# A change to a kernel

A Trainium2 kernel in raw Bass for eight cores. Each change is traced through the code before it is run; then its result is given, and at the end why.

## The inputs

From the reference program:

~~~python
D_MODEL = 2048
BATCH = 8
SEQ = 2048
DEPTH = 1
CHUNK = 64
SUB_CHUNK = 16
N_SUB = CHUNK // SUB_CHUNK
A_HEADS = 8
A_HEAD_DIM = 128
A_WIDTH = A_HEADS * A_HEAD_DIM
B_HEADS = 4
B_KEY_DIM = 128
B_VAL_DIM = 256
B_KEY_WIDTH = B_HEADS * B_KEY_DIM
B_VAL_WIDTH = B_HEADS * B_VAL_DIM
GK_RANK = 16
GATE_LOGIT_NORMALIZER = 16.0
IN_WIDTH = 4 * A_WIDTH + 2 * B_KEY_WIDTH + 2 * B_VAL_WIDTH + GK_RANK + 2 * D_MODEL
FFN_HIDDEN = -(-(8 * D_MODEL) // (3 * 256)) * 256
N_MOD = 6
EPS = 1e-6
kernel_name = "hgrn2_gla_parallel_hybrid_adaln"
def setup_inputs(seed: int = 0) -> dict:
    key = jax.random.key(seed)
    ks = jax.random.split(key, 20)
    D, L = D_MODEL, DEPTH
    def nrm(k, shape, s):
        return jax.random.normal(k, shape, jnp.float32) * s
    return {
        "x": nrm(ks[0], (BATCH, SEQ, D), 1.0),
        "c": nrm(ks[1], (BATCH, D), 1.0),
        "w_ada": nrm(ks[2], (L, D, N_MOD * D), 0.5 * D ** -0.5),
        "b_ada": nrm(ks[3], (L, N_MOD * D), 0.01),
        "norm1_w": 1.0 + nrm(ks[4], (L, D), 0.02),
        "w_in": nrm(ks[5], (L, D, IN_WIDTH), D ** -0.5),
        "w_gk2": nrm(ks[6], (L, GK_RANK, B_KEY_WIDTH), GK_RANK ** -0.5),
        "b_gk2": nrm(ks[7], (L, B_KEY_WIDTH), 0.01),
        "lb_param": nrm(ks[8], (L + 1, A_WIDTH), 0.5),
        "a_norm_w": 1.0 + nrm(ks[9], (L, A_HEAD_DIM), 0.02),
        "b_norm_w": 1.0 + nrm(ks[10], (L, B_VAL_DIM), 0.02),
        "w_up_a": nrm(ks[11], (L, A_WIDTH, D), A_WIDTH ** -0.5),
        "w_up_b": nrm(ks[12], (L, B_VAL_WIDTH, D), B_VAL_WIDTH ** -0.5),
        "w_o": nrm(ks[13], (L, D, D), D ** -0.5),
        "norm2_w": 1.0 + nrm(ks[14], (L, D), 0.02),
        "w_ffn_in": nrm(ks[15], (L, D, 2 * FFN_HIDDEN), D ** -0.5),
        "w_ffn_out": nrm(ks[16], (L, FFN_HIDDEN, D), FFN_HIDDEN ** -0.5),
        "final_norm_w": 1.0 + nrm(ks[17], (D,), 0.02),
    }
~~~

## The kernel

This version passes the check below. Parts that the changes do not touch are left out, as marked.

~~~python
import numpy as np
import concourse.bass as bass
import concourse.mybir as mybir
from concourse.bass_utils import run_bass_kernel_spmd
from contextlib import ExitStack
F32 = mybir.dt.float32
BF16 = mybir.dt.bfloat16
AF = mybir.ActivationFunctionType
ALU = mybir.AluOpType
D = 2048
T = 2048
ST = 1024
NST = T // ST
KC = 16
EPS = 1e-6
UNIT = 512
EPOCH = 30000
NSLOT = 7
SM_BADA = 0
SM_N1 = 96
SM_N2 = 112
SM_NF = 128
SM_LB0 = 144
SM_LB1 = 152
SM_ANW = 160
SM_BNW = 161
SM_BGK = 163
SM_CT = 167
NSM = 183
class Sem:
    def __init__(self, h):
        self.h = h
        self.count = 0
class Tl:
    def __init__(self, base, name, off, ncols, dtype, parts=128, p0=0):
# ... lines 36 to 49 left out
        self.keys = tuple((name, u) for u in range(off // UNIT, (off + size - 1) // UNIT + 1))
    def cols(self, lo, hi, p0=None, parts=None):
        p0 = self.p0 if p0 is None else p0
        parts = self.parts if parts is None else parts
        return Tl(self.base, self.name, self.off + lo * self.esz, hi - lo, self.dtype, parts, p0)
class Tracker:
    def __init__(self, nc, es):
        self.nc = nc
        self.es = es
        self.eng = {'pe': nc.tensor, 'act': nc.scalar, 'dve': nc.vector, 'pool': nc.gpsimd, 'sp': nc.sync}
        self.cnt = {e: 0 for e in self.eng}
        self.esems = {e: [] for e in self.eng}
        self.known = {e: {} for e in self.eng}
        self.lastw = {}
        self.readers = {}
        self.nsem = 0
        self.ninst = 0
    def newsem(self, name):
        self.nsem += 1
        return Sem(self.es.enter_context(self.nc.semaphore(f"{name}_{self.nsem}")))
    def _cursem(self, e):
        ep = self.cnt[e] // EPOCH
        while len(self.esems[e]) <= ep:
            self.esems[e].append(self.newsem(f"e_{e}"))
        return self.esems[e][ep]
    def _wait(self, e, sem, val):
        if self.known[e].get(sem, 0) < val:
            self.eng[e].wait_ge(sem.h, val)
            self.known[e][sem] = val
            self.ninst += 1
    def op(self, e, fns, reads=(), writes=(), dsem=None):
        if not isinstance(fns, (list, tuple)):
            fns = [fns]
        deps = {}
        def add(ev):
            s, v = ev
            if deps.get(s, 0) < v:
                deps[s] = v
        for t in reads:
            for k in t.keys:
                w = self.lastw.get(k)
                if w:
                    add(w)
        for t in writes:
            for k in t.keys:
                w = self.lastw.get(k)
                if w:
                    add(w)
                for ev in self.readers.get(k, {}).items():
                    add(ev)
        own = self._cursem(e) if dsem is None else None
        for s, v in deps.items():
            if e == 'pe' and s in self.esems['pe']:
                continue
            self._wait(e, s, v)
        if dsem is not None and dsem.count > 0:
            self._wait(e, dsem, dsem.count)
        ins = None
        for fn in fns:
            ins = fn(self.eng[e])
            self.ninst += 1
        if dsem is None:
            self.cnt[e] += 1
            local = (self.cnt[e] - 1) % EPOCH + 1
            ins.then_inc(own.h, 1)
            ev = (own, local)
        else:
            dsem.count += 16
            ins.then_inc(dsem.h, 16)
            ev = (dsem, dsem.count)
        for t in reads:
            for k in t.keys:
                r = self.readers.setdefault(k, {})
                if r.get(ev[0], 0) < ev[1]:
                    r[ev[0]] = ev[1]
        for t in writes:
            for k in t.keys:
                self.lastw[k] = ev
                self.readers[k] = {}
        return ev
    def finish(self):
        pass
class _Stop(Exception):
    pass
def build_nc(dbg=None, stop_after=None):
    nc = bass.Bass("TRN2", target_bir_lowering=False)
    def din(name, shape):
        return nc.dram_tensor(name, list(shape), F32, kind="ExternalInput").ap()
# ... lines 138 to 149 left out
    outT = nc.dram_tensor("outT", [16, 128, T], F32, kind="ExternalOutput").ap()
    scr_d = nc.dram_tensor("scr", [96 * 128], F32, kind="Internal").ap()
    dbg_out = {}
    if dbg:
        for nm, ncols in dbg.items():
            dbg_out[nm] = nc.dram_tensor("dbg_" + nm, [128, ncols], F32, kind="ExternalOutput").ap()
    with ExitStack() as es:
        tr = Tracker(nc, es)
        KB = 1024
        R1b = es.enter_context(nc.sbuf_tensor("R1", [128, 64 * KB // 4], F32))
        R23b = es.enter_context(nc.sbuf_tensor("R23", [128, 92 * KB // 4], F32))
        WRb = es.enter_context(nc.sbuf_tensor("WR", [128, NSLOT * 4 * KB // 4], F32))
        CSb = es.enter_context(nc.sbuf_tensor("CS", [128, 47 * KB // 8], F32))
        PBb = es.enter_context(nc.psum_tensor("PB", [128, 4096], F32))
        class PsT(Tl):
            def __init__(self, base, name, off, ncols, dtype, parts=128, p0=0):
                self.base, self.name, self.off, self.ncols, self.dtype = base, name, off, ncols, dtype
                self.parts, self.p0 = parts, p0
                self.esz = 2 if dtype == BF16 else 4
                lo = off // self.esz
                self.ap = base[p0:p0 + parts, lo:lo + ncols]
                size = ncols * self.esz
                self.keys = tuple((name, u) for u in range(off // UNIT, (off + size - 1) // UNIT + 1))
            def cols(self, lo, hi, p0=None, parts=None):
                p0 = self.p0 if p0 is None else p0
                parts = self.parts if parts is None else parts
                return PsT(self.base, self.name, self.off + lo * self.esz, hi - lo, self.dtype, parts, p0)
        pd = [PsT(PBb, "PB", i * 4096, 1024, F32) for i in range(2)]
# ... lines 178 to 181 left out
        po = PsT(PBb, "PB", 14336, 512, F32)
        pq = PsT(PBb, "PB", 8192, 1024, F32)
        pr = PsT(PBb, "PB", 12288, 1024, F32)
        def r1(off, n, dt):
            return Tl(R1b, "R1", off, n, dt)
        def r23(off, n, dt, parts=128):
            return Tl(R23b, "R23", off, n, dt, parts)
        def cs(off, n, dt, parts=128):
            return Tl(CSb, "CS", off, n, dt, parts)
# ... lines 191 to 193 left out
        ident = cs(o, 128, BF16); o += 256
        ones = cs(o, 128, BF16); o += 256
        smalls = cs(o, NSM, F32); o += 768
        mod = cs(o, 96, F32); o += 384
# ... lines 198 to 212 left out
        assert o <= 17 * KB + 512
        def sm(c0, n=1):
            return smalls.cols(c0, c0 + n)
        hT = [r1(kc * 2048, 1024, BF16) for kc in range(16)]
        yT = [r1(32 * KB + c * 2048, 1024, BF16) for c in range(16)]
        xres = [r23(58 * KB + fc * 4096, 1024, F32) if fc < 8 else r1(32 * KB + (fc - 8) * 4096, 1024, F32) for fc in range(16)]
        mg = [r23(c * 2048, 1024, BF16) for c in range(16)]
        xall = [r23(fc * 4096, 1024, F32) for fc in range(16)]
# ... lines 221 to 225 left out
        esem = [tr.newsem("e") for _ in range(18)]
        osem = [tr.newsem("o") for _ in range(16)]
        wslot = [0]
        tsem = [tr.newsem("t") for _ in range(4)]
        tcount = [0]
        pdi = [0]
        bank = [PsT(PBb, "PB", i * 2048, 512, F32) for i in range(4)]
        def act(out, in_, func, bias=None, scale=None, reads=(), extra_w=()):
            kw = {}
            if bias is not None:
                kw['bias'] = bias.ap if isinstance(bias, Tl) else bias
            if scale is not None:
                kw['scale'] = scale.ap if isinstance(scale, Tl) else scale
            rd = [in_] + [x for x in (bias, scale) if isinstance(x, Tl)] + list(reads)
            tr.op('act', lambda e: e.activation(out=out.ap, in_=in_.ap, func=func, **kw), reads=rd, writes=[out])
        def tt(out, in0, in1, op, eng='dve'):
            tr.op(eng, lambda e: e.tensor_tensor(out=out.ap, in0=in0.ap, in1=in1.ap, op=op), reads=[in0, in1], writes=[out])
        def ts(out, in0, s1, s2, op0, op1):
            rd = [in0] + [x for x in (s1, s2) if isinstance(x, Tl)]
            a1_ = s1.ap if isinstance(s1, Tl) else s1
            a2_ = s2.ap if isinstance(s2, Tl) else s2
            tr.op('dve', lambda e: e.tensor_scalar(out=out.ap, in0=in0.ap, scalar1=a1_, scalar2=a2_, op0=op0, op1=op1),
                  reads=rd, writes=[out])
        def stt(out, in0, scalar, in1, op0, op1):
            rd = [in0, in1] + ([scalar] if isinstance(scalar, Tl) else [])
            sc = scalar.ap if isinstance(scalar, Tl) else scalar
            tr.op('dve', lambda e: e.scalar_tensor_tensor(out=out.ap, in0=in0.ap, scalar=sc, in1=in1.ap, op0=op0, op1=op1),
                  reads=rd, writes=[out])
        def dma(q, out, in_, sem, reads=(), writes=()):
            o_ap = out.ap if hasattr(out, 'keys') else out
            i_ap = in_.ap if hasattr(in_, 'keys') else in_
            tr.op(q, lambda e: e.dma_start(out=o_ap, in_=i_ap), reads=list(reads), writes=list(writes), dsem=sem)
        def wload(src, ncols):
            i = wslot[0] % NSLOT
            wslot[0] += 1
            t = Tl(WRb, "WR", i * 4096, ncols, BF16)
            full = Tl(WRb, "WR", i * 4096, 2048, BF16)
            dma('pool', t, src, wsem[i], writes=[full])
            return t
        def nextpd():
            pdi[0] += pdi[0] % 2
            p = pd[pdi[0] // 2 % 2]
            pdi[0] += 2
            return p
        def nextbank():
            p = bank[pdi[0] % 4]
            pdi[0] += 1
            return p
        def xload(fc, s_):
            i = wslot[0] % NSLOT
            wslot[0] += 1
            t = Tl(WRb, "WR", i * 4096, 1024, F32)
            dma('pool', t, xT[fc, :, s_ * ST:(s_ + 1) * ST], wsem[i], writes=[t])
            return t
        fine_next = [False]
        def dense(src, acts, ncols=128):
            nk = len(acts)
            w = wload(src, nk * ncols)
            p = nextpd()
            fine = fine_next[0]
            fine_next[0] = False
            for half in range(2):
                c0, c1 = half * 512, (half + 1) * 512
                if fine:
                    for kc in range(nk):
                        tr.op('pe', lambda e, kc=kc, c0=c0, c1=c1: e.matmul(
                            p.ap[0:ncols, c0:c1], w.ap[:, kc * ncols:(kc + 1) * ncols], acts[kc].ap[:, c0:c1],
                            start=(kc == 0), stop=(kc == nk - 1)),
                            reads=[w, acts[kc].cols(c0, c1)], writes=[p.cols(c0, c1)])
                    continue
                fns = [(lambda e, kc=kc: e.matmul(p.ap[0:ncols, c0:c1], w.ap[:, kc * ncols:(kc + 1) * ncols],
                                                  acts[kc].ap[:, c0:c1], start=(kc == 0), stop=(kc == nk - 1)))
                       for kc in range(nk)]
                tr.op('pe', fns, reads=[w] + [a.cols(c0, c1) for a in acts], writes=[p.cols(c0, c1)])
            return p
        def squares(xc, sq):
            act(sq, xc, AF.Square)
        def add_squares(sq, p, i, n=16):
            nc_ = sq.ncols
            for c0 in range(0, nc_, 512):
                tr.op('pe', lambda e, c0=c0: e.matmul(p.ap[:, c0:c0 + 512], ones.ap, sq.ap[:, c0:c0 + 512],
                                                      start=(i == 0), stop=(i == n - 1)),
                      reads=[ones, sq.cols(c0, c0 + 512)], writes=[p.cols(c0, c0 + 512)])
        def add_sum(acc, p, stop):
            for c0 in (0, 512):
                tr.op('pe', lambda e, c0=c0: e.matmul(p.ap[:, c0:c0 + 512], ones_f.ap, acc.ap[:, c0:c0 + 512], start=True, stop=stop),
                      reads=[ones_f, acc.cols(c0, c0 + 512)], writes=[p.cols(c0, c0 + 512)])
        def rsqrt_mean(dst, p):
            act(dst, p, AF.Ln, bias=EPS, scale=1.0 / D)
            act(dst, dst, AF.Exp, scale=-0.5)
        def half_tiles(ws, acts, hf, evac, fine=False):
            nk = len(acts)
            c0, c1 = hf * 512, hf * 512 + 512
            for i, w in enumerate(ws):
                p = nextbank()
                mm = [(lambda e, kc=kc, p=p, w=w: e.matmul(p.ap[:, 0:512], w.ap[:, kc * 128:(kc + 1) * 128], acts[kc].ap[:, c0:c1],
                                                           start=(kc == 0), stop=(kc == nk - 1)))
                      for kc in range(nk)]
                if fine and i == 0:
                    for kc in range(nk):
                        tr.op('pe', mm[kc], reads=[w, acts[kc].cols(c0, c1)], writes=[p])
                else:
                    tr.op('pe', mm, reads=[w] + [a.cols(c0, c1) for a in acts], writes=[p])
                evac(i, p)
        def debug_dump(nm, t):
            if nm in dbg_out:
                n = dbg_out[nm].shape[1]
                if t.dtype == BF16:
                    stg = r23(88 * KB, n, F32)
                    act(stg, t, AF.Copy)
                    t = stg
                dma('sp', dbg_out[nm][0:t.parts, 0:t.ncols], t, xsem[0], reads=[t])
        def chk(nm):
            if stop_after == nm:
                raise _Stop()
        try:
            for fc in range(16):
                dma('pool', xall[fc], xT[fc, :, 0:ST], esem[2 + fc], writes=[xall[fc]])
            dma('sp', smalls, smalls_d[:, :], osem[0], writes=[smalls])
            dma('sp', wgk2, wgk2_d[:, :], osem[1], writes=[wgk2])
            tr.op('dve', lambda e: e.memset(cm.ap, 1.0), writes=[cm])
            tr.op('dve', lambda e: e.memset(cm.ap.rearrange("p (c t) -> p c t", t=64)[:, :, 0:1], 0.0), writes=[cm])
            tr.op('dve', lambda e: e.memset(ones.ap, 1.0), writes=[ones])
            tr.op('dve', lambda e: e.memset(ones_f.ap, 1.0), writes=[ones_f])
            for t_ in persA + persB:
                tr.op('dve', lambda e, t_=t_: e.memset(t_.ap, 0.0), writes=[t_])
            tr.op('dve', lambda e: e.memset(condz.ap, 0.0), writes=[condz])
            tr.op('act', lambda e: e.activation(out=condz.ap.rearrange("p (k m) -> p k m", m=32)[:, :, 0:1],
                                                in_=sm(SM_CT, 16).ap.rearrange("p (k o) -> p k o", o=1), func=AF.Silu),
                  reads=[smalls], writes=[condz])
            tt(lbt, sm(SM_LB0, 8), sm(SM_LB1, 8), ALU.subtract)
            act(lb, lbt, AF.Sigmoid)
            act(omlb, lb, AF.Identity, bias=1.0, scale=-1.0)
            act(fsc, omlb, AF.Identity, scale=0.5)
            tt(fof, lb, fsc, ALU.add)
            act(nanw, sm(SM_ANW), AF.Identity, scale=-1.0)
            act(nbgk, sm(SM_BGK, 4), AF.Identity, scale=-1.0)
            sh1 = lambda fc: mod.cols(4 * (fc // 2) + 2 + fc % 2, 4 * (fc // 2) + 3 + fc % 2)
            gt1 = lambda fc: mod.cols(32 + fc, 33 + fc)
            sh2 = lambda fc: mod.cols(48 + fc, 49 + fc)
            gt2 = lambda fc: mod.cols(80 + fc, 81 + fc)
            sqringA = [r23(72 * KB, 1024, BF16), r23(74 * KB, 1024, BF16)]
            rsA = r23(76 * KB, 1024, F32)
            rowbuf = [cs(18 * KB, 512, F32), r23(84 * KB, 512, F32)]
            m128 = cs(20 * KB, 512, BF16)
            def ada_block(blk, p=None):
                p = nextpd() if p is None else p
                row = p.cols(0, 512)
                for kq in range(4):
                    w = wload(w_ada_d[blk * 4 + kq], 2048)
                    fns = [(lambda e, j=j, w=w, kq=kq: e.matmul(row.ap[32 * j:32 * j + 32, :],
# ... lines 377 to 379 left out
                           for j in range(4)]
                    tr.op('pe', fns, reads=[w, condz], writes=[row])
                rb = rowbuf[blk % 2 if blk < 8 else 0]
                act(rb, row, AF.Copy)
                def turn():
                    col = p.cols(512, 516)
                    fns = [(lambda e, j=j: e.matmul(p.ap[:, 512 + j:513 + j], rb.ap[:, j * 128:(j + 1) * 128], ones_f.ap[:, 0:1],
                                                    start=True, stop=True)) for j in range(4)]
                    tr.op('pe', fns, reads=[rb, ones_f], writes=[col])
                    tt(mod.cols(4 * blk, 4 * blk + 4), col, sm(SM_BADA + 4 * blk, 4), ALU.add)
                    if blk < 8:
                        stt(a1.cols(2 * blk, 2 * blk + 2), mod.cols(4 * blk, 4 * blk + 2), 1.0, sm(SM_N1 + 2 * blk, 2),
                            ALU.add, ALU.mult)
                    if blk == 19:
                        stt(a2, mod.cols(64, 80), 1.0, sm(SM_N2, 16), ALU.add, ALU.mult)
                return turn
            for i in range(16):
                squares(xall[i], sqringA[i % 2])
                add_squares(sqringA[i % 2], pq, i)
            rsqrt_mean(rsA, pq)
            early_w = [Tl(R1b, "R1", 32 * KB + i * 4096, 2048, BF16) for i in range(2)]
            early = [(pd[0], early_w[0]), (pd[1], early_w[1])]
            def gk_part(p, kc, c0):
                j = kc % 4
                tr.op('pe', lambda e: e.matmul(p.ap[32 * j:32 * j + 32, c0:c0 + 512], wgkl.ap[:, kc * 32:(kc + 1) * 32],
                                               hT[kc].ap[:, c0:c0 + 512], start=(kc < 4), stop=(kc >= 12), tile_position=(0, 32 * j)),
                      reads=[wgkl, hT[kc].cols(c0, c0 + 512)], writes=[p.cols(c0, c0 + 512)])
            def early_pair(b):
                for c0 in (0, 512):
                    for kc in (2 * b, 2 * b + 1):
                        gk_part(pq, kc, c0)
                for p, w in early:
                    for kc in (2 * b, 2 * b + 1):
                        for c0 in (0, 512):
                            tr.op('pe', lambda e, p=p, w=w, kc=kc, c0=c0: e.matmul(
                                p.ap[:, c0:c0 + 512], w.ap[:, kc * 128:(kc + 1) * 128], hT[kc].ap[:, c0:c0 + 512],
                                start=(kc == 0), stop=(kc == 15)),
                                reads=[w, hT[kc].cols(c0, c0 + 512)], writes=[p.cols(c0, c0 + 512)])
            for blk in range(8):
                turn = ada_block(blk, pr)
                if blk == 0:
                    dma('pool', wgkl, w_gkl_d[:, :], csem[2], writes=[wgkl])
                    for i in range(2):
                        dma('pool', early_w[i], w_in_d[40 + i], esem[i], writes=[early_w[i]])
                else:
                    early_pair(blk - 1)
                f0, f1 = 2 * blk, 2 * blk + 1
                for f in (f0, f1):
                    tt(xall[f], xall[f], rsA, ALU.mult)
                turn()
                act(hT[f0], xall[f0], AF.Identity, bias=sh1(f0), scale=a1.cols(f0, f0 + 1))
                ts(hT[f1], xall[f1], a1.cols(f1, f1 + 1), sh1(f1), ALU.mult, ALU.add)
            dma('pool', ident, cst_d[:, 0:128], csem[1], writes=[ident])
            dma('pool', m2, cst_d[:, 128:640], csem[0], writes=[m2])
            dma('pool', m128, cst_d[:, 640:1152], csem[2], writes=[m128])
            early_pair(7)
            ada_next = [8]
            turns = []
            def ada_step(p=None):
                if ada_next[0] < 24:
                    turns.append(ada_block(ada_next[0], p))
                    ada_next[0] += 1
            def ada_turn():
                while turns:
                    turns.pop(0)()
# ... lines 445 to 447 left out
            def mkset(base):
                S = BSet()
                t = [r23(base + i * 2048, 1024, BF16) for i in range(10)]
                S.B0, S.B1, S.B2 = t[0], t[1], t[2]
                S.B3 = [t[3], t[4]]
                S.B4 = [t[5], t[6]]
                S.B5 = t[7]
                S.B6 = [t[8], t[9]]
                S.B7 = r23(base + 20 * KB, 512, BF16)
                S.B8 = [r23(base + 21 * KB, 512, BF16), r23(base + 22 * KB, 512, BF16)]
                return S
# ... lines 459 to 469 left out
            def H(t, hf):
                return t.cols(hf * 512, hf * 512 + 512)
            def slots(src, acts, evac):
                nk = len(acts)
                w = wload(src, nk * 128)
                p = nextpd()
                fine = fine_next[0]
                fine_next[0] = False
                for half in range(2):
                    c0, c1 = half * 512, (half + 1) * 512
                    mm = [(lambda e, kc=kc, c0=c0, c1=c1: e.matmul(p.ap[:, c0:c1], w.ap[:, kc * 128:(kc + 1) * 128],
                                                                  acts[kc].ap[:, c0:c1], start=(kc == 0), stop=(kc == nk - 1)))
                          for kc in range(nk)]
                    if fine:
                        for kc in range(nk):
                            tr.op('pe', mm[kc], reads=[w, acts[kc].cols(c0, c1)], writes=[p.cols(c0, c1)])
                    else:
                        tr.op('pe', mm, reads=[w] + [a.cols(c0, c1) for a in acts], writes=[p.cols(c0, c1)])
                    evac(half, p.cols(c0, c1))
                    yield
            def transposes(src, dst):
                fns = [(lambda e, b=b: e.transpose(pt_bf[:, b * 128:(b + 1) * 128], src.ap[:, b * 128:(b + 1) * 128], ident.ap))
                       for b in range(8)]
                tr.op('pe', fns, reads=[src, ident], writes=[pt])
                tr.op('act', lambda e: e.activation(out=dst.ap, in_=pt_bf, func=AF.Copy), reads=[pt], writes=[dst])
            by_dma = [False]
            def turned(*pairs):
                if by_dma[0]:
                    for src, dst in pairs:
                        sem = tsem[tcount[0] % 4]
                        tcount[0] += 1
                        tr.op('sp', lambda e, src=src, dst=dst: e.dma_start_transpose(
                            out=dst.ap.rearrange("t (b c) -> t b c", c=128), in_=src.ap), reads=[src], writes=[dst], dsem=sem)
            def copy_act(dst, src):
                act(dst, src, AF.Copy)
            def copy_dve(dst, src):
                tr.op('dve', lambda e: e.tensor_copy(out=dst.ap, in_=src.ap), reads=[src], writes=[dst])
            def scan_h(dst, src):
                for hf in range(2):
                    d_, s_, c_ = H(dst, hf), H(src, hf), H(cm, hf)
                    tr.op('dve', lambda e, d_=d_, s_=s_, c_=c_: e.tensor_tensor_scan(
                        out=d_.ap, data0=c_.ap, data1=s_.ap, initial=0.0, op0=ALU.mult, op1=ALU.add),
                        reads=[c_, s_], writes=[d_])
            def kdec_and_ebl(S, hf, C=64):
                nch = 512 // C
                b1, b0, f3 = H(S.B1, hf), H(S.B0, hf), H(F3, hf)
                vv = lambda t: t.ap.rearrange("p (c t) -> p c t", t=C)
                tr.op('dve', lambda e: e.tensor_tensor(
                    out=vv(b1), in0=vv(b0), in1=vv(f3)[:, :, C - 1:C].broadcast_to([128, nch, C]), op=ALU.mult),
                    reads=[b0, f3], writes=[b1])
                eb = S.ebl.cols(hf * nch, hf * nch + nch)
                tr.op('dve', lambda e: e.tensor_copy(out=eb.ap.rearrange("p (c o) -> p c o", o=1),
                                                     in_=vv(f3)[:, :, C - 1:C]),
                      reads=[f3], writes=[eb])
            def cumsum128_fix(t):
                for hf in range(2):
                    th = H(t, hf)
                    v4 = th.ap.rearrange("p (b two t) -> p b two t", two=2, t=64)
                    tr.op('dve', lambda e, v4=v4: e.tensor_tensor(out=v4[:, :, 1, :], in0=v4[:, :, 1, :],
                                                                 in1=v4[:, :, 0, 63:64].broadcast_to([128, 4, 64]), op=ALU.add),
                          reads=[th], writes=[th])
            deferred = []
            def flush_deferred():
                while deferred:
                    deferred.pop(0)()
            class Tail:
                def __init__(self, S, dv, pers, nw, ychunks, C):
                    self.S, self.dv, self.pers, self.nw, self.ychunks, self.C = S, dv, pers, nw, ychunks, C
                    self.ne = dv // 128
                    self.by_dma = by_dma[0]
                    self.nch = 512 // C
                def T1(self):
                    transposes(self.S.B1, self.S.B5)
                def T3(self, ec):
                    transposes(self.S.B3[ec], self.S.B6[ec])
                def A(self, hf):
                    S = self.S
                    fns = [(lambda e, j=j, blk=4 * hf + j: e.matmul(pa.ap[:, j * 128:(j + 1) * 128],
                                                                    S.B0.ap[:, blk * 128:(blk + 1) * 128],
                                                                    S.B2.ap[:, blk * 128:(blk + 1) * 128], start=True, stop=True))
                           for j in range(4)]
                    tr.op('pe', fns, reads=[H(S.B0, hf), H(S.B2, hf)], writes=[pa])
                    tt(S.masked[hf], pa, m2 if self.C == 64 else m128, ALU.mult)
                def KV(self, hf):
                    S, dv, ne, nch, C = self.S, self.dv, self.ne, self.nch, self.C
# ... lines 555 to 557 left out
                    for ci in range(nch):
# ... lines 559 to 562 left out
                        else:
                            blk, p0, kp = c, 0, 128
                            bk, sl = (ps, po)[ci // 2], ci % 2
                        loc.append((ci, c, bk, sl))
                        for ec in range(ne):
                            fns.append(lambda e, sl=sl, ec=ec, blk=blk, p0=p0, kp=kp, bk=bk: e.matmul(
# ... lines 569 to 613 left out
                    def fin():
                        for ec in range(ne):
                            tt(t_t, o_sb[ec if ne > 1 else hf], rstd_t, ALU.mult)
                            stt(H(self.ychunks[ec], hf), t_t, self.nw.cols(ec, ec + 1), H(S.B4[ec], hf), ALU.mult, ALU.mult)
# ... lines 618 to 653 left out
            def gk_low():
                gk_done[0] = True
                p = nextpd()
                for c0 in (0, 512):
                    for kc in range(16):
                        gk_part(p, kc, c0)
                copy_act(gkl, p)
            def nothing():
                yield
                yield
            def frontB(h, S, pre=None):
                if h == 0 and not gk_done[0]:
                    gk_low()
# ... lines 667 to 675 left out
                for half in range(2):
                    c0, c1 = half * 512, (half + 1) * 512
                    tr.op('pe', lambda e, c0=c0, c1=c1: e.matmul(p.ap[:, c0:c1], wgk2.ap[:, h * 128:(h + 1) * 128],
                                                                 gkl.ap[:, c0:c1], start=True, stop=True),
                          reads=[wgk2, gkl], writes=[p.cols(c0, c1)])
                for hf in range(2):
                    act(H(F0, hf), H(p, hf), AF.Exp, bias=nbgk.cols(h, h + 1), scale=-1.0)
# ... lines 683 to 694 left out
                yield
                g = slots(w_in_d[36 + h], hT, lambda hf, p: tt(H(S.B0, hf), p, H(F4, hf), ALU.mult))
                for hf in range(2):
                    next(g)
# ... lines 699 to 701 left out
                turned((S.B3[0], S.B6[0]), (S.B3[1], S.B6[1]), (S.B1, S.B5))
                yield from slots(w_in_d[32 + h], hT, lambda hf, p: stt(H(S.B2, hf), p, 128.0 ** -0.5, H(F3, hf), ALU.mult, ALU.mult))
                yield from slots(w_in_d[48 + 2 * h], hT, lambda hf, p: act(H(S.B4[0], hf), p, AF.Silu))
                yield from slots(w_in_d[49 + 2 * h], hT, lambda hf, p: act(H(S.B4[1], hf), p, AF.Silu))
            def plan(tail, own, kind):
                n = {'A': 8, 'B': 12, 'C': 8}[kind]
                at = [[] for _ in range(n)]
                if tail is not None:
                    t = tail
                    if t.ne == 1:
# ... lines 712 to 719 left out
                elif kind == 'A':
                    at[6].append((own.T3, 0))
                elif kind == 'B':
                    at[8].append((own.T3, 0))
                    at[9].append((own.T3, 1))
                    at[10].append((own.T1,))
                return at
            def run_with(gen, at):
                for i, _ in enumerate(gen):
                    flush_deferred()
                    for st in (at[i] if i < len(at) else ()):
                        st[0](*st[1:])
            sqD = [r23(38 * KB, 1024, BF16), r23(40 * KB, 1024, BF16)]
            rsD = r23(42 * KB, 1024, F32)
            tmE = [r23(46 * KB + i * 2048, 512, F32) for i in range(4)]
            actT = [r23(Wb + j * 2048, 1024, BF16) for j in range(11)]
            sg = r23(54 * KB, 1024, F32)
            sqA, accA = r1(28 * KB, 1024, F32), r1(24 * KB, 1024, F32)
            sqG = [r23(0, 1024, BF16), r23(2 * KB, 1024, BF16)]
            sqGf, accG = [r23(4 * KB, 1024, F32), r23(8 * KB, 1024, F32)], r23(12 * KB, 1024, F32)
            sqDf, accD = [r23(38 * KB, 1024, F32), r23(54 * KB, 1024, F32)], r23(32 * KB, 1024, F32)
            h2 = mg
            def next_input(s_):
                def first(i):
                    xc = xload(i, s_)
                    if i > 1:
                        tt(accA, accA, sqA, ALU.add)
                    squares(xc, sqA if i else accA)
                for i in range(16):
                    first(i)
                    yield
                tt(accA, accA, sqA, ALU.add)
                yield
                add_sum(accA, pr, True)
                rsqrt_mean(pr, pr)
                yield
                for i in range(16):
                    xc = xload(i, s_)
                    tt(xc, xc, pr, ALU.mult)
                    act(hT[i], xc, AF.Identity, bias=sh1(i), scale=a1.cols(i, i + 1))
                    yield
            def pull(g):
                for _ in g:
                    return
            final_steps = []
            for s in range(NST):
                tok = slice(s * ST, (s + 1) * ST)
                heads = [('B', 0), ('A', 0), ('A', 1), ('B', 1), ('A', 2), ('A', 3), ('B', 2), ('A', 4), ('A', 5), ('B', 3), ('A', 6), ('A', 7)]
                tail = None
                for i, (kind, h) in enumerate(heads):
                    S = bsets[(i + 1) % 2]
# ... lines 771 to 774 left out
                    else:
                        own = Tail(S, 256, persB[h], sm(SM_BNW, 2), [yT[8 + 2 * h], yT[9 + 2 * h]], 128)
                        front = frontB(h, S, pd if s == 0 and i == 0 else None)
                    at = plan(tail, own, kind)
                    if s == 0 and i % 3 != 0:
                        at[0].append((ada_step,))
                        at[2].append((ada_turn,))
                    if i == 0:
                        for j, steps in enumerate(final_steps):
# ... lines 784 to 786 left out
                def sigs(fc):
                    return Fw[2 * (fc % 3)], Fw[2 * (fc % 3) + 1]
                def gateC(base, fc, dst):
                    p = []
                    for _ in slots(w_in_d[base + fc], hT, lambda hf, q: p.append(q)):
                        yield
                    act(dst, p[0].cols(0, 1024), AF.Sigmoid)
                def upC(src, ys, dst):
                    p = []
                    for _ in slots(src, ys, lambda hf, q: p.append(q)):
                        yield
                    tt(dst, p[0].cols(0, 1024), dst, ALU.mult)
                def phaseC_front(fc):
                    sa, sb = sigs(fc)
                    yield from gateC(56, fc, sa)
                    yield from gateC(72, fc, sb)
                def phaseC_back(fc):
                    sa, sb = sigs(fc)
                    for _ in upC(w_upb_d[fc], yT[8:16], sb):
                        pass
                    for _ in upC(w_upa_d[fc], yT[0:8], sa):
                        pass
                    tt(mg[fc], sa, sb, ALU.add)
                def two_fronts():
                    yield from phaseC_front(0)
                    yield from phaseC_front(1)
                def residual(fc):
                    dma('sp', xres[fc], xT[fc, :, tok], xsem[fc], writes=[xres[fc]])
                run_with(two_fronts(), plan(tail, None, 'C'))
                flush_deferred()
                for fc in range(8):
                    residual(fc)
                phaseC_back(0)
                for fc in range(2, 16):
                    for _ in phaseC_front(fc):
                        pass
                    if s == 0 and fc < 14:
                        ada_step(pr)
                    phaseC_back(fc - 1)
                    ada_turn()
                phaseC_back(15)
                for fc in range(8, 16):
                    residual(fc)
                fine_next[0] = True
                for fc in range(10):
                    p = dense(w_o_d[fc], mg)
                    stt(xres[fc], p, gt1(fc), xres[fc], ALU.mult, ALU.add)
                    squares(xres[fc], sqDf[fc % 2] if fc else accD)
                    if fc > 1:
                        tt(accD, accD, sqDf[(fc - 1) % 2], ALU.add)
                ws = [wload(w_o_d[fc], 2048) for fc in range(10, 16)]
                tt(accD, accD, sqDf[1], ALU.add)
                pend = [lambda: add_sum(accD, pq, False)]
                def evacD(hf):
                    def evac(i, p):
                        x_ = H(xres[10 + i], hf)
                        stt(x_, p, gt1(10 + i), x_, ALU.mult, ALU.add)
                        if pend:
                            pend.pop()()
                        sq = H(sqD[i % 2], hf)
                        squares(x_, sq)
                        pend.append(lambda: add_squares(sq, pq.cols(hf * 512, hf * 512 + 512), 10 + i))
                    return evac
                def norm2(hf):
                    rsqrt_mean(H(rsD, hf), pq.cols(hf * 512, hf * 512 + 512))
                    yield
                    for i in range(16):
                        tm = tmE[i % 4]
                        tt(tm, H(xres[i], hf), H(rsD, hf), ALU.mult)
                        act(H(h2[i], hf), tm, AF.Identity, bias=sh2(i), scale=a2.cols(i, i + 1))
                        yield
                def then(evac, gen, counts):
                    def both(i, p):
                        evac(i, p)
                        if i == 0 and pend and evac_last[0]:
                            pend.pop()()
                        for _ in range(counts[i]):
                            pull(gen)
                    return both
                evac_last = [False]
                half_tiles(ws, mg, 0, evacD(0))
                half_tiles(ws, mg, 1, then(evacD(1), norm2(0), [1, 3, 3, 3, 4, 4]))
                evac_last[0] = True
                ws = [wload(w_fi_d[(i % 2) * 44 + i // 2], 2048) for i in range(6)]
                def evacF(hf):
                    def evac(i, p):
                        if i % 2 == 0:
                            act(H(sg, hf), p, AF.Silu)
                        else:
                            tt(H(actT[i // 2], hf), p, H(sg, hf), ALU.mult)
                    return evac
                half_tiles(ws, h2, 0, then(evacF(0), norm2(1), [2, 4, 4, 4, 3, 0]), fine=True)
                half_tiles(ws, h2, 1, evacF(1), fine=True)
                ahead = next_input(s + 1) if s + 1 < NST else iter(())
                last, held = s + 1 == NST, []
                rsG = r23(16 * KB, 1024, F32) if last else F5
                for q in range(4):
                    for j in range(3 if q == 0 else 0, 11):
                        hc = q * 11 + j
                        p = dense(w_fi_d[hc], h2)
                        act(sg, p, AF.Silu)
                        p = dense(w_fi_d[44 + hc], h2)
                        tt(actT[j], p, sg, ALU.mult)
                        pull(ahead)
                        if last and q == 3 and j < 10:
                            w = Tl(R1b, "R1", j * 3072, 1408, BF16)
                            dma('pool', w, w_fo_d[j, :, 3 * 1408:4 * 1408], esem[2 + j], writes=[w])
                            held.append(w)
                    if last and q == 3:
                        break
                    for fc in range(16):
                        if fc == 0:
                            fine_next[0] = True
                        p = dense(w_fo_d[fc, :, q * 1408:(q + 1) * 1408], actT)
                        stt(xres[fc], p, gt2(fc), xres[fc], ALU.mult, ALU.add)
                        if q == 3:
                            squares(xres[fc], accG if fc == 0 else sqGf[fc % 2] if fc < 14 else sqG[fc % 2])
                            if 1 < fc < 15:
                                tt(accG, accG, sqGf[(fc - 1) % 2], ALU.add)
                            if fc == 15:
                                add_sum(accG, pq, False)
                                add_squares(sqG[0], pq, 14)
                        elif fc % 2:
                            pull(ahead)
                if last:
                    held += [wload(w_fo_d[fc, :, 3 * 1408:4 * 1408], 1408) for fc in range(10, 16)]
                    def finish(hf, fc):
                        x_ = H(xres[fc], hf)
                        stt(x_, x_, sm(SM_NF + fc), H(rsG, hf), ALU.mult, ALU.mult)
                        dma('sp', outT[fc, :, s * ST + hf * 512:s * ST + hf * 512 + 512], x_, osem[fc], reads=[x_])
                    def root(hf):
                        rsqrt_mean(H(rsG, hf), pq.cols(hf * 512, hf * 512 + 512))
                    def evacG(hf):
                        def evac(i, p):
                            x_ = H(xres[i], hf)
                            stt(x_, p, gt2(i), x_, ALU.mult, ALU.add)
                            if pend:
                                pend.pop()()
                            sq = H(sqG[i % 2], hf)
                            squares(x_, sq)
                            pend.append(lambda: add_squares(sq, pq.cols(hf * 512, hf * 512 + 512), i))
                            if hf == 1:
                                root(0) if i == 0 else finish(0, i - 1)
                        return evac
                    half_tiles(held, actT, 0, evacG(0), fine=True)
                    half_tiles(held, actT, 1, evacG(1))
                    finish(0, 15)
                    pend.pop()()
                    root(1)
                    for fc in range(16):
                        finish(1, fc)
                    break
                if s + 1 < NST:
                    gk_low()
                add_squares(sqG[1], pq, 15)
                rsqrt_mean(rsG, pq)
                def final(fc, tok=tok, rsG=rsG):
                    stt(xres[fc], xres[fc], sm(SM_NF + fc), rsG, ALU.mult, ALU.mult)
                    dma('sp', outT[fc, :, tok], xres[fc], osem[fc], reads=[xres[fc]])
                final_steps = [[(final, fc) for fc in fcs] for fcs in
                               ([0, 1], [2], [3, 4], [5], [6, 7], [12], [8, 9], [10], [11, 13], [14], [15])]
        except _Stop:
            pass
        for sx in xsem + osem:
            if sx.count > 0:
                tr._wait('sp', sx, sx.count)
        print("instructions:", tr.ninst, "sems:", tr.nsem, "pe:", tr.cnt['pe'], "act:", tr.cnt['act'], "dve:", tr.cnt['dve'])
    return nc
def _colchunks(W):
    K, N = W.shape
    return np.ascontiguousarray(W.reshape(K // 128, 128, N // 128, 128).transpose(2, 1, 0, 3)).reshape(N // 128, 128, (K // 128) * 128)
def _pcol(v):
    return np.ascontiguousarray(v.reshape(-1, 128).T)
def make_consts():
    ident = np.eye(128, dtype=np.float32)
    j = np.arange(128)[:, None]
    i = np.arange(128)[None, :]
    m2 = ((j // 64 == i // 64) & (j <= i)).astype(np.float32)
    m2t = np.tile(m2, (1, 4))
    m128t = np.tile((j <= i).astype(np.float32), (1, 4))
    return np.concatenate([ident, m2t, m128t], axis=1)
def prep_inputs(x, c, w_ada, b_ada, norm1_w, w_in, w_gk2, b_gk2, lb_param, a_norm_w, b_norm_w,
                w_up_a, w_up_b, w_o, norm2_w, w_ffn_in, w_ffn_out, final_norm_w):
    f = lambda a: np.asarray(a, dtype=np.float32)
    x, c = f(x), f(c)
    w_in0 = f(w_in)[0]
    w_in_ng = np.concatenate([w_in0[:, :7168], w_in0[:, 7184:]], axis=1)
    order = np.concatenate([np.concatenate([2048 + 256 * b + np.arange(256), 256 * b + np.arange(256)]) for b in range(8)]
                           + [np.arange(4096, 12288)])
    w_ada0, b_ada0 = f(w_ada)[0][:, order], f(b_ada)[0][order]
    wgkl_32 = np.zeros((128, 16, 32), np.float32)
    wgkl_32[:, :, :16] = w_in0[:, 7168:7184].reshape(16, 128, 16).transpose(1, 0, 2)
    wgkl_32 = wgkl_32.reshape(128, 512)
    wgk2_4 = np.zeros((4, 32, 512), np.float32)
    wgk2_4[:, :16] = f(w_gk2)[0]
    wgk2_4 = wgk2_4.reshape(128, 512)
# ... lines 983 to 997 left out
    sm_common[:, SM_N2:SM_N2 + 16] = _pcol(f(norm2_w)[0])
    sm_common[:, SM_NF:SM_NF + 16] = _pcol(f(final_norm_w))
    sm_common[:, SM_LB0:SM_LB0 + 8] = _pcol(f(lb_param)[0])
    sm_common[:, SM_LB1:SM_LB1 + 8] = _pcol(f(lb_param)[1])
# ... lines 1002 to 1005 left out
    for b in range(8):
# ... lines 1007 to 1010 left out
        m["xT"] = np.ascontiguousarray(x[b].T).reshape(16, 128, T)
        in_maps.append(m)
    return in_maps
_NC_CACHE = {}
def kernel(**inputs):
    in_maps = prep_inputs(**inputs)
    if "nc" not in _NC_CACHE:
        _NC_CACHE["nc"] = build_nc()
    nc = _NC_CACHE["nc"]
    res = run_bass_kernel_spmd(nc, in_maps, core_ids=list(range(8)))
    out = np.empty((8, T, D), np.float32)
    for b in range(8):
        out[b] = res.results[b]["outT"].reshape(D, T).T
    return out
~~~

## The check

Each version is built for the chip and then run in the instruction-level simulator with its race detector on. The run must end, and the outputs must be finite and agree with the reference within bounds. A version can fail by a data race, a semaphore race, a deadlock, NaN or inf, wrong values, a read of memory that it has not written, or a refusal by the build. The simulator fills memory that was never written with NaN and refuses most reads of bytes that still belong to an earlier tile. The race detector takes semaphore waits and drains, with what follows from them, as order. Queue order serves between TensorE's matmuls and transposes, except in the row-tile case below; on another engine it does not order a compute instruction's write after an earlier compute instruction's read, whatever the distance. It also counts as data races, when nothing orders them, two engines on one PSUM bank and 32-partition quadrant, reads included; two matmuls from different row tiles of one tiling mode into one bank and quadrant; and two Pool instructions in which different Q7 cores both read or both write the same 16 partitions, the cores being counted from each operand's start partition. A wait on an engine's compute instruction covers its earlier compute instructions. Most reads of SBUF or PSUM bytes last written under another tensor's name are refused, padding included.

## Change 1, to the kernel above

~~~diff
--- before.py
+++ after.py
@@ -314,11 +314,13 @@
             act(dst, p, AF.Ln, bias=EPS, scale=1.0 / D)
             act(dst, dst, AF.Exp, scale=-0.5)
         def half_tiles(ws, acts, hf, evac, fine=False):
+            span_tiles(ws, acts, hf * 512, 512, evac, fine)
+        def span_tiles(ws, acts, c0, n, evac, fine=False):
             nk = len(acts)
-            c0, c1 = hf * 512, hf * 512 + 512
+            c1 = c0 + n
             for i, w in enumerate(ws):
                 p = nextbank()
-                mm = [(lambda e, kc=kc, p=p, w=w: e.matmul(p.ap[:, 0:512], w.ap[:, kc * 128:(kc + 1) * 128], acts[kc].ap[:, c0:c1],
+                mm = [(lambda e, kc=kc, p=p, w=w: e.matmul(p.ap[:, 0:n], w.ap[:, kc * 128:(kc + 1) * 128], acts[kc].ap[:, c0:c1],
                                                            start=(kc == 0), stop=(kc == nk - 1)))
                       for kc in range(nk)]
                 if fine and i == 0:
@@ -910,31 +912,37 @@
                             pull(ahead)
                 if last:
                     held += [wload(w_fo_d[fc, :, 3 * 1408:4 * 1408], 1408) for fc in range(10, 16)]
-                    def finish(hf, fc):
-                        x_ = H(xres[fc], hf)
-                        stt(x_, x_, sm(SM_NF + fc), H(rsG, hf), ALU.mult, ALU.mult)
-                        dma('sp', outT[fc, :, s * ST + hf * 512:s * ST + hf * 512 + 512], x_, osem[fc], reads=[x_])
-                    def root(hf):
-                        rsqrt_mean(H(rsG, hf), pq.cols(hf * 512, hf * 512 + 512))
-                    def evacG(hf):
+                    def finish(c0, n, fc):
+                        x_ = xres[fc].cols(c0, c0 + n)
+                        stt(x_, x_, sm(SM_NF + fc), rsG.cols(c0, c0 + n), ALU.mult, ALU.mult)
+                        dma('sp', outT[fc, :, s * ST + c0:s * ST + c0 + n], x_, osem[fc], reads=[x_])
+                    def root(c0, n):
+                        rsqrt_mean(rsG.cols(c0, c0 + n), pq.cols(c0, c0 + n))
+                    def sums(sq, c0, n, i):
+                        tr.op('pe', lambda e: e.matmul(pq.ap[:, c0:c0 + n], ones.ap, sq.ap, start=(i == 0), stop=(i == 15)),
+                              reads=[ones, sq], writes=[pq.cols(c0, c0 + n)])
+                    def evacG(c0, n, prev):
                         def evac(i, p):
-                            x_ = H(xres[i], hf)
-                            stt(x_, p, gt2(i), x_, ALU.mult, ALU.add)
+                            x_ = xres[i].cols(c0, c0 + n)
+                            stt(x_, p.cols(0, n), gt2(i), x_, ALU.mult, ALU.add)
                             if pend:
                                 pend.pop()()
-                            sq = H(sqG[i % 2], hf)
+                            sq = sqG[i % 2].cols(c0, c0 + n)
                             squares(x_, sq)
-                            pend.append(lambda: add_squares(sq, pq.cols(hf * 512, hf * 512 + 512), i))
-                            if hf == 1:
-                                root(0) if i == 0 else finish(0, i - 1)
+                            pend.append(lambda: sums(sq, c0, n, i))
+                            if prev:
+                                root(*prev) if i == 0 else finish(*prev, i - 1)
+                                if i == 15:
+                                    finish(*prev, 15)
                         return evac
-                    half_tiles(held, actT, 0, evacG(0), fine=True)
-                    half_tiles(held, actT, 1, evacG(1))
-                    finish(0, 15)
+                    prev = None
+                    for c0, n in ((0, 512), (512, 256), (768, 256)):
+                        span_tiles(held, actT, c0, n, evacG(c0, n, prev), fine=(c0 == 0))
+                        prev = (c0, n)
                     pend.pop()()
-                    root(1)
+                    root(*prev)
                     for fc in range(16):
-                        finish(1, fc)
+                        finish(*prev, fc)
                     break
                 if s + 1 < NST:
                     gk_low()
~~~

### Trace

1. The diff, hunk by hunk.
- Hunk 1: `half_tiles` calls `span_tiles(ws, acts, hf * 512, 512, ...)`; the matmul writes `p.ap[:, 0:n]` of `bank[0..3]` (PB bytes 0..8191), with `writes=[p]` for the whole bank.
- Hunk 2: `finish`, `root`, `evacG` take `(c0, n)`; the new `sums` replaces `add_squares` and writes `pq.cols(c0, c0+n)`; three spans (0,512), (512,256), (768,256); `finish(*prev, 15)` moves into `evac`. Touched: `pq` (banks 4 and 5), `rsG`, `sqG`, `xres`, `actT`, `held`, `osem[fc]`, `pend`.

2. Hunk 1, old callers. With `c0 = hf*512` and `n = 512`, `c1` and the output slice take their old values. For n = 256 the output is [128,256] fp32 inside one bank, and the moving operand `acts[kc].ap[:, 512:768]` is 256 wide. Shapes agree. The evacuation reads `p.cols(0, 256)`, exactly the columns written. The next matmul into that bank declares all four keys, so it waits on the VectorE `stt` recorded as reader of the first two.

3. Layout of `pq`. It starts at byte 8192 with 1024 fp32 columns, and `UNIT = 512` bytes gives 128 columns per key.
- Span 0: bytes 8192..10239, bank 4, keys 16..19.
- Span 1: bytes 10240..11263, bank 5, keys 20, 21.
- Span 2: bytes 11264..12287, bank 5, keys 22, 23.

Spans 1 and 2 share bank 5 and have disjoint keys. `ones` is 128 wide, so every `sums` writes all 128 partitions, all four quadrants. In the passing code each half had a bank of its own.

4. Issue order of `sums` and `root`. `evac(i)` pops the pending sum first, then appends its own.
- Span 0: i=0 finds `pend` empty, since the `then` wrapper drained it with `evac_last[0]` set; i=1 issues sums(0,i=0); i=15 issues sums(0,14).
- Span 1: i=0 issues sums(0,15), then `root(0,512)`; i=1 issues sums(512,0) and `finish(0,512,0)`; i=15 issues sums(512,14) and the finishes for fc 14 and 15.
- Span 2: i=0 issues sums(512,15), `squares`, then `root(512,256)`; i=1 issues sums(768,0).
- After the loop: sums(768,15), `root(768,256)`, sixteen finishes.

Each span receives 16 sums, one root and 16 finishes.

5. Does `start=True` of span 2 damage span 1's accumulation? The Trainium skill, "PSUM — Partial Sum Buffer", states that the first matmul of a group clears the written-bits of the whole bank on the quadrants it writes, but not the data. It also states that matmuls complete in program order. sums(512,15) is issued at span 2, i=0, before sums(768,0) at i=1, so span 1's group is closed by then. Columns 512..767 keep their data for ScalarE. The values hold.

6. Is the ScalarE read of bank 5 kept apart from the TensorE write to bank 5? The read is `act(dst, p, AF.Ln, bias=EPS, scale=1.0 / D)` in `root(512,256)`, on keys 20, 21. It waits on the PE semaphore for sums(512,15), so it follows that write. The next write to the bank is sums(768,0) with `writes=[pq.cols(c0, c0 + n)]`, keys 22, 23. The readers of keys 22, 23 are from earlier phases, and the Ln is recorded only under 20, 21. The write keys give no wait on the Ln.

7. Do the reads of sums(768,0) order it? `reads=[ones, sq]`, where `sq = sqG[0].cols(768, 1024)` is R23 bytes 1536..2047, key 3. Its writer is `squares(x_, sq)` at span 2, i=0. In `evac` that line stands before `root(*prev)`. If the square has ScalarE count n, the Ln has n+1 and the Exp n+2. TensorE waits for n. A wait covers the engine's earlier instructions, and the Ln is a later one.

8. Does an indirect chain close it? Between the Ln and sums(768,0) TensorE issues only the matmul group of tile i=1. That group reads `held[1]` and `actT`, both written long before. It writes a bank last read four tiles earlier, by the `stt` of span 1, i=13, a VectorE instruction issued before the Ln. VectorE first waits on this root in `finish(512,256,0)`, which reads `rsG`; that is issued at i=1 after the pop, and TensorE has not waited on it. In the other direction, the Ln waits only on sums(512,15). So the Ln read of bank 5, columns 512..767, and the matmul write of bank 5, columns 768..1023, are unordered on all four quadrants. The same skill page states that two engines on one bank and quadrant collide even at disjoint columns, and the check counts this as a data race.

9. Extent of the race. sums(768,1) waits on the square of i=1, whose count n+3 lies after the Ln and Exp, so it is ordered. Exactly one pair is open. At the boundary of spans 0 and 1 the Ln reads bank 4 while sums(512,0) writes bank 5, which are different banks. The final `root(768,256)` waits on sums(768,15), and no matmul follows it.

10. SBUF keys. `sqG` is bf16: 256 columns are 512 bytes, one key each (key 2 for span 1 and key 3 for span 2 in `sqG[0]`). The square at i+2 waits on the sum of i as reader of that key. `xres` and `rsG` are fp32, two keys per 256 columns, aligned. `rsG` at 16 KiB of R23 is written by `root` before any `finish` of that span reads it. The `Tl` constructor is partly left out; its key line is printed.

11. `osem[fc]`. Each now carries three stores in this phase. `if dsem is not None and dsem.count > 0: self._wait(e, dsem, dsem.count)` makes SP wait for the full earlier count before it issues the next store, so one DMA per semaphore is in flight. The stores cover disjoint `outT` columns: 1024..1535, 1536..1791, 1792..2047. The closing loop waits for every final count. No wait refers to an event issued later, so no cycle forms.

12. Weights and build. `held[10..15]` occupy six of seven ring slots, and no `wload` follows, so three passes read intact weights. No buffer grows. Operand kinds are unchanged: one PSUM input per `stt`, fp32 matmul output of at most 512 columns.

13. Weighing. Shapes, values, semaphores and space close in steps 2, 5, 10, 11 and 12. The fault is in steps 6 to 8: the Ln of `root(512,256)` and sums(768,0) touch bank 5 from two engines with no semaphore path between them. The detector judges by waits, not timing, so this holds on every schedule. The forecast is a data race, a PSUM bank conflict reported in the last span of the kernel.

Verdict before the run: it fails with a data race (chance of passing: 6 in 100).

### Result

The version failed with a data race.

~~~text
PsumBankConflict: PSUM bank conflict (core 0): PE WRITE(PB) and the earlier Activation READ(PB) both use PSUM bank 5, partitions 0-31, and nothing orders them: the earlier instruction is Activation instruction #1025 and engine PE is only synchronized with Activation instructions through #1024.
Prior Instruction I-28242 : ACT Activation out=[dt.float32@R23_set+4608:[[23552, 128], [1, 256]]] in=[dt.float32@PB_set+2560:[[4096, 128], [1, 256]], 0.000001, 0.00048828125, 0] func=ActivationFunctionType.Ln  update:S[e_act_66]++1
Current Instruction I-28260 :  PE Matmult out=[dt.float32@PB_set+2816:[[4096, 128], [1, 256]]] in=[dt.bfloat16@R23_set+768:[[47104, 128], [1, 256]], dt.bfloat16@CS_set+2688:[[12032, 128], [1, 128]]] start_tensor_calc=True stop_tensor_calc=False tile_size=(128, 128) tile_position=(0, 0)  update:S[e_pe_67]++1
~~~

## Trying a fix

Steps 6 to 8 found this. PE's matmul at PB+2816 is sums(768,0); Activation #1025 at PB+2560 is the Ln of root(512,256), and #1024 is the square that PE waits on. The repair keys the write of `sums` by bank, so that every earlier bank reader is awaited.

~~~diff
--- before.py
+++ after.py
@@ -921,5 +921,5 @@
                     def sums(sq, c0, n, i):
                         tr.op('pe', lambda e: e.matmul(pq.ap[:, c0:c0 + n], ones.ap, sq.ap, start=(i == 0), stop=(i == 15)),
-                              reads=[ones, sq], writes=[pq.cols(c0, c0 + n)])
+                              reads=[ones, sq], writes=[pq.cols(c0 // 512 * 512, c0 // 512 * 512 + 512)])
                     def evacG(c0, n, prev):
                         def evac(i, p):
~~~

For sums(768,0) the write keys become 20 to 23, so TensorE waits on the Ln recorded under 20 and 21. That Ln waits only on sums(512,15), issued earlier, so no cycle forms. Span 0 keeps keys 16 to 19. The last root still finds its sums under 22 and 23. No buffer or semaphore is added. The remaining risk is a second fault in the phase's tail, hidden by the stop at this conflict. Chance of passing: 94 in 100.

The patched version passed the check.

The pass confirms the forecast: one write declaration removes the conflict, and no second fault shows. The patched version was not run on a chip. It cures the fault: TensorE now waits for the Ln before it writes that bank. It gives up their overlap, which the bank rule forbids, and that of the Ln with the matmuls queued behind this one, and keeps all three spans. The printed `add_squares` calls on `pq` and the `writes=[p]` of `span_tiles` already cover whole banks.

## Why change 1 failed

The rule that decides the case comes from the Trainium skill, "PSUM — Partial Sum Buffer": two engines on one bank and quadrant collide even at disjoint columns. Before the change each half of `pq` filled a bank, so the keys of a half were the keys of its bank, and a matmul into it waited for its earlier readers. On a chip an overlap raises the collision error and can give the reader wrong data, by the same page; whether the two overlap in time there was not run.

The trace in hindsight. The forecast was right, and steps 3 and 6 to 8 decided it; those steps hold. Step 9's single open pair agrees with the patched version, where one write declaration was enough. Step 10 rested in part on the `Tl` constructor, which is partly left out, and said so. Step 5's claim that span 1's sums survive the start of span 2 is still not tested: the patched version keeps both spans in one bank, but the Ln has read span 1's columns before that start. The simulator pass agrees with steps 2, 10, 11 and 12, whose lines the patch keeps.

To carry over. When a change cuts a PSUM accumulator into pieces narrower than a 2 KiB bank and dependencies are tracked by byte range, map each piece to its bank and 32-partition quadrants. Where two pieces share both, look for a wait, direct or through other waits, between every two accesses from different engines, whichever comes first; here they were a read of one piece and the next matmul into its neighbour. Compare the count that the later access waits for with the count of the earlier one.
